# A change to a kernel

A Trainium2 kernel in raw Bass. Each change is traced through the code before it is run; then its result is given, and at the end why.

## The inputs

From the reference program:

~~~python
D_MODEL = 1024
BATCH = 1
SEQ = 512
DEPTH = 2
DEC_BATCH = 1
DEC_SEQ = 256
PAST_LEN = 128
GRID_W = 64
HEAD_DIM = 64
ROPE_THETA = 10000.0
NORM_EPS = 1e-6
Q_BLOCK = 128
A_Q_HEADS = 4
A_KV_HEADS = 2
CONV_CH = 256
CONV_WIDTH = 31
C_Q_HEADS = 4
C_KV_HEADS = 2
WINDOW = 128
GLA_HEADS = 4
GLA_DK = 64
GLA_DV = 64
GLA_RANK = 16
GLA_TAU = 16.0
GLA_CHUNK = 64
N_BRANCH = 4
BRANCH_W = 256
N_EXPERTS = 16
EXPERT_FF = 1024
EC_CAPACITY = 2
PLE_DIM = 256
A_COLS = (A_Q_HEADS + 2 * A_KV_HEADS) * HEAD_DIM
B_COLS = 2 * CONV_CH
C_COLS = (C_Q_HEADS + 2 * C_KV_HEADS) * HEAD_DIM
D_COLS = GLA_HEADS * (2 * GLA_DK + 2 * GLA_DV) + 2 * GLA_RANK
G_COLS = N_BRANCH * D_MODEL
IN_COLS = A_COLS + B_COLS + C_COLS + D_COLS + G_COLS
kernel_name = 'hybrid_parallel_encoder_ec_moe'
F32 = jnp.float32
~~~

The reference program's inputs, by name, type and shape:

~~~text
x_prompt: float32 [1, 512, 1024]
x_sample: float32 [1, 256, 1024]
p_prompt: float32 [2, 1, 512, 256]
p_sample: float32 [2, 1, 256, 256]
norm_mix: float32 [2, 1024]
w_in: float32 [2, 1024, 6688]
qk_norm: float32 [2, 2, 64]
sink_logit: float32 [2, 4]
conv_dw: float32 [2, 31, 256]
conv_dw_b: float32 [2, 256]
conv_ln_g: float32 [2, 256]
conv_ln_b: float32 [2, 256]
gla_w2: float32 [2, 2, 16, 256]
gla_b2: float32 [2, 2, 256]
gla_norm: float32 [2, 64]
w_branch: float32 [2, 4, 256, 1024]
w_out: float32 [2, 1024, 1024]
norm_ffn: float32 [2, 1024]
w_router: float32 [2, 1024, 16]
w_gate_e: float32 [2, 16, 1024, 1024]
w_up_e: float32 [2, 16, 1024, 1024]
w_down_e: float32 [2, 16, 1024, 1024]
norm_ple: float32 [2, 1024]
w_ple_gate: float32 [2, 1024, 1024]
w_ple_proj: float32 [2, 256, 1024]
norm_final: float32 [1024]
~~~

## The kernel

This version passes the check below. Parts that the changes do not touch are left out, as marked.

~~~python
from contextlib import ExitStack
import concourse.bass as bass
from concourse import mybir
import numpy as np
F32 = mybir.dt.float32
F32R = mybir.dt.float32r
I32 = mybir.dt.int32
U32 = mybir.dt.uint32
ALU = mybir.AluOpType
ACT = mybir.ActivationFunctionType
AX = mybir.AxisListType
DEPTH, D, SEQ, DEC = 2, 1024, 512, 256
TOK = SEQ + DEC
NT = TOK // 128
GROUPS = [(0, SEQ // 128), (SEQ // 128, NT)]
TILE_GROUP = [GROUPS[0]] * (SEQ // 128) + [GROUPS[1]] * (DEC // 128)
KT = D // 128
HD = 64
EPS = 1e-6
UC = 2592
IN_COLS = UC + 4 * D
# ... lines 22 to 24 left out
NE, CAPP, CAPS = 16, 2 * SEQ // 16, 2 * DEC // 16
CAP = CAPP + CAPS
# ... lines 27 to 37 left out
S_P = S_E + ES * NE
# ... lines 39 to 41 left out
LAND = [(R_E[j] + ES * NE // RING + (j < 8)) * 16 for j in range(RING)]
RAW, SPLIT = 8, 4
NF, FRAW, FSPLIT = NB * D // 128, 3, 2
F_ROPE, F_Z, F_ATT, F_CONV, F_GLA, F_SCAN, F_GLB, F_TAIL = 0, 5, 7, 16, 18, 24, 25, 31
NTAP = 8
F_UNITS = [n for n in range(48) if n >= 16 or n % 4 == 0]
T_N0, T_G, T_P, T_N1 = 0, 12, 24, 30
# ... lines 49 to 55 stand in the diff
AD_P, ADPL = 12, 24
K_ID = 0
K_WM = 128
K_CUM = K_WM + 384
K_IND = K_CUM + 6 * 128
K_GM = K_IND + 2
# ... lines 62 to 69 stand in the diff
    c[:, K_WM + 256:K_WM + 384] = np.where(i[None, :] <= i[:, None], 0, -1e30)
    same = (i[:, None] // 64) == (i[None, :] // 64)
    j, q = i[:, None], i[None, :]
# ... lines 73 to 77 left out
    for n, m in enumerate(mats):
        c[:, K_CUM + n * 128:K_CUM + (n + 1) * 128] = np.asarray(m, np.float32) / 16
# ... lines 80 to 85 left out
    def tables(pos, dim):
        inv = np.float32(10000.0) ** (-np.arange(0, dim, 2, dtype=np.float32) / np.float32(dim))
        a = pos.astype(np.float32)[:, None] * inv[None, :]
        return np.cos(a), np.sin(a)
    s = np.arange(SEQ)
# ... lines 91 to 93 left out
    ca = np.concatenate([rc, rc, cc, cc], 1)
    sa = np.concatenate([-rs, rs, -cs, cs], 1)
    cp = np.concatenate([tc, tc], 1)
    sp = np.concatenate([-ts, ts], 1)
# ... lines 98 to 100 left out
def build(nc, x_p, x_s, p_p, p_s, norm_mix, w_in, qk_norm, sink, conv_w, conv_b, ln_g, ln_b, gla_w2, gla_b2,
          gla_norm, w_branch, w_out, norm_ffn, w_router, w_gate, w_up, w_down, norm_ple, w_pg, w_pp,
          norm_final, consts, y_p, y_s):
    ctx = ExitStack()
    with ctx:
        def sb(name, shape, dt=F32):
            return ctx.enter_context(nc.sbuf_tensor(name, shape, dt))
        def sem(name):
            return ctx.enter_context(nc.semaphore(name))
        x_d = nc.dram_tensor("x_res", [TOK, D], F32).ap()
        g_d = nc.dram_tensor("gate_logits", [NF, 128, TOK], F32).ap()
        h2_d = nc.dram_tensor("h2_rows", [TOK, D], F32).ap()
        cst = sb("cst", [128, K_N])
# ... lines 114 to 122 left out
        wr = sb("wr", [128, KT, NE])
# ... lines 124 to 141 left out
        M0 = U0 + (NT * UC * 4 + 31) // 32 * 32
        MIX = 45568
        END = M0 + MIX + TOK * 4
        fence = sb("fence", [128, (END - base) // 4])
        assert nc.sbuf_base <= nc.sbuf_usable_end
        def at(name, shape, off, dt=F32):
            return nc.alloc_sbuf_tensor_at(name, shape, dt, offset=off)
        raw = [at(f"raw{i}", [128, 1024], R0 + i * 4096) for i in range(RAW)]
        raw += [at(f"raw{RAW + i}", [128, 1024], H0 + i * 4096) for i in range(RING - RAW)]
        hT = [at(f"hT{n}", [128, KT, TOK], H0 + n * KT * TOK * 4, F32R) for n in range(2)]
        merged = at("merged", [128, KT, TOK], H0 + KT * TOK * 4)
        u = at("u", [128, NT, UC], U0)
        rows = at("rows", [128, NT, D], U0)
        gain = at("gain", [128, D], U0 + NT * D * 4)
        pp = at("pp", [128, NT, D], U0 + (NT * D + D) * 4)
        xnb = at("xnb", [128, 2, D], U0 + (2 * NT * D + D) * 4)
        prow = at("prow", [128, NT, PLE], U0 + (2 * NT * D + D) * 4)
        h2b = pp
        h2t = [raw[4 + n][:].rearrange("p (k n) -> p k n", n=128) for n in range(4)]
        gsig = at("gsig", [128, NT, 512], M0 + 4 * 8192)
        whi = [at(f"whi{n}", [128, 1024], M0 + n * 4096, F32R) for n in range(SPLIT)]
        wlo = [at(f"wlo{n}", [128, 1024], M0 + (SPLIT + n) * 4096, F32R) for n in range(SPLIT)]
        oT = [at(f"oT{n}", [128, 2, TOK], M0 + 4 * 8192 + n * 2 * TOK * 4, F32R) for n in range(2)]
        ur = at("ur", [128, NT, UC], U0, F32R)
        ublk = u[:, :, 0:2048].rearrange("p t (b h n) -> p t b h n", h=2, n=256)
        urblk = ur[:, :, 0:2048].rearrange("p t (b h n) -> p t b h n", h=2, n=256)
        gates0 = at("gates0", [128, NB, NT, 128], M0 + 4 * 8192)
        gates = (gates0, u[:, :, 2048:2560].rearrange("p t (i n) -> p i t n", n=128))
        fhi = [at(f"fhi{n}", [128, KT, 128], R0 + (4 + 2 * n) * 4096, F32R) for n in range(FSPLIT)]
        flo = [at(f"flo{n}", [128, KT, 128], R0 + (5 + 2 * n) * 4096, F32R) for n in range(FSPLIT)]
        fout = [raw[3][:, 0:TOK], at("fout1", [128, TOK], M0 + MIX)[:]]
        e_at = [H0 + 4 * 4096, H0 + 2 * KT * TOK * 4]
        def moe(name, shape, dt=F32):
            n = 4
            for v in shape[1:]:
                n *= v
            off = e_at[0]
            e_at[0] = (off + n + 31) // 32 * 32
            assert e_at[0] <= e_at[1]
            return at(name, shape, off, dt)
        xe = moe("xe", [CAP, D])
# ... lines 183 to 189 stand in the diff
        lsm = moe("lsm", [128, NT])
        scores = moe("scores", [64 + NE, DEC])
        upper = moe("upper", [NE, 2, CAPP])
# ... lines 193 to 200 stand in the diff
        top = moe("top", [64 + NE, CAPP])
        topi = moe("topi", [64 + NE, CAPP], U32)
        m_at = [M0]
        def mix(name, shape, dt=F32):
# ... lines 205 to 209 left out
            assert m_at[0] <= M0 + MIX, name
            return at(name, shape, off, dt)
# ... lines 212 to 251 left out
        m_at[0] = M0
        la = at("la", [128, NT, 512], M0 + 4 * 8192)
# ... lines 254 to 258 left out
        BOTH = m_at[0] - M0
# ... lines 260 to 262 left out
        w3 = at("w3", [98, 512], M0 + BOTH, F32R)
        assert m_at[0] <= M0 + 4 * 8192
        PS = ctx.enter_context(nc.psum_tensor("PS", [128, 8, 512], F32))
# ... lines 266 to 271 left out
        s_xin = [sem(f"s_xin{i}") for i in range(NT)]
# ... lines 273 to 282 left out
        s_thi = sem("s_thi")
        s_tlo = sem("s_tlo")
        s_acc = sem("s_acc")
        s_ea = sem("s_ea")
# ... lines 287 to 339 left out
        s_ga = sem("s_ga")
        s_sil = sem("s_sil")
        s_hid = sem("s_hid")
# ... lines 343 to 349 stand in the diff
        w_out_f = w_out.rearrange("l k n -> (l k) n")
        wg_f = w_gate.rearrange("l e k n -> (l e k) n")
        wu_f = w_up.rearrange("l e k n -> (l e k) n")
# ... lines 353 to 364 left out
        def branch_bank(k):
            kind, m = T_UNITS[k]
            return PS[:, (4, 3, 5)[m] if kind == "D" else 3, :].rearrange("p (k n) -> p k n", n=256)
# ... lines 368 to 377 left out
        P_DVE, P_ACT = 3, 9
        def pp_bank(n):
            return (1, 4, 5)[n % 3]
# ... lines 381 to 387 stand in the diff
            return {F_Z + 1: 2, F_CONV + 1: 4}.get(f, 6)
        def gate_evicted(l, f):
# ... lines 390 to 392 left out
        def wait_alone(eng, sem_, value):
            value = eng.to_reg(value)
            eng.wait_ge(s_cst, 16)
            eng.wait_ge(sem_, value)
        def accumulated(eng, chunks, step_, t):
            if t < NT - 1:
                eng.wait_ge(s_acc, chunks * (NT - 1) + (t + 1))
            else:
                eng.wait_ge(s_used, step_ + (1 + SPLIT))
        @block.sync
        def _(sp):
            def fetch(j, src, r0, nk, c0, n):
                sp.dma_start(cols(raw[j], nk, n),
                             src[bass.ds(r0, nk * 128), :][:, bass.ds(c0, n)].rearrange("(k p) n -> p k n", p=128)
# ... lines 407 to 410 left out
            def load_x(t, l=0):
                src = x_d[t * 128:(t + 1) * 128, :]
                if l == 0:
                    src = x_p[0, t * 128:(t + 1) * 128, :] if t < 4 else x_s[0, (t - 4) * 128:(t - 3) * 128, :]
                sp.dma_start(rows[:, t, :], src).then_inc(s_xin[t], 16)
            load_x(0)
            sp.dma_start(gain[:], norm_mix[0:1, :].broadcast_to([128, D])).then_inc(s_id, 16)
            sp.dma_start(cst[:, 0:128], consts[:, 0:128]).then_inc(s_id, 16)
            for l in range(DEPTH):
                for ck in range(NCH):
                    for j in range(4):
                        load(l * SPL + ck * 4 + j, ck % 2 * 4 + j, w_in_f, l * D + j * 256, 2, ck * CW, CW)
                        if l == 0 and ck == 0 and j == 0:
                            load_x(1)
                    if l == 0 and ck == 0:
                        for t in range(2, NT):
                            load_x(t)
                        sp.dma_start(cst[:, 128:K_N], consts[:, 128:K_N]).then_inc(s_cst, 16)
                def load_gate(f):
# ... lines 430 to 433 left out
                    sp.dma_start(raw[f % FRAW][:].rearrange("p (k n) -> p k n", n=128),
                                 w_in_f[bass.ds(l * D, D), UC + f % NB * D + f // NB * 128:UC + f % NB * D + f // NB * 128 + 128]
                                 .rearrange("(k p) n -> p k n", p=128)).then_inc(s_fraw[f % FRAW], 16)
                def load_branch(g):
                    sp.wait_ge(s_lo, l * SPL + (S_G + g + 1))
                    sp.dma_start(raw[g][:].rearrange("p (k n) -> p k n", n=128),
                                 w_br_f[bass.ds(l * (NB * 256), NB * 256), g * 128:(g + 1) * 128]
# ... lines 441 to 469 left out
                for g in range(2, 10):
                    if g < 8:
                        load_gates(g)
                    if g >= 2:
                        j = g - 2
                        load(l * SPL + (S_O + j), j, w_out_f, l * D + (j % 4) * 256, 2, (j // 4) * 512, 512)
# ... lines 476 to 480 left out
                for n, (src, t0, nt) in enumerate(((p_p, 0, 4), (p_s, 4, 2))):
                    sp.dma_start(prow[:, t0:t0 + nt, :],
                                 src.rearrange("l a s d -> (l a s) d")[bass.ds(l * (nt * 128), nt * 128), :]
                                 .rearrange("(t p) d -> p t d", p=128)).then_inc(s_pin, 16)
# ... lines 485 to 488 left out
                def expert(e, s):
                    if s < 16:
                        fetch(s % RING, (wg_f, wu_f)[s // 4 % 2], l * (NE * D) + e * D + s % 4 * 256, 2, s // 8 * 512, 512)
                    else:
                        j = s - 16
                        fetch(s % RING, wd_f, l * (NE * FF) + e * FF + (j // 4 * 512 + j % 2 * 256), 2, j // 2 % 2 * 512, 512)
# ... lines 495 to 504 left out
                store_row(NT - 1)
                for s in range(1, 4):
# ... lines 507 to 515 stand in the diff
                with sp.Fori(0, NE - 1) as e:
# ... lines 517 to 528 stand in the diff
                sp.dma_start(dst, rows[:, t, :]).then_inc(s_yo, 16)
            sp.wait_ge(s_yo, 16 * NT)
        @block.gpsimd
        def _(pool):
            def wait(s, value):
                if isinstance(value, int):
                    pool.wait_ge(s, value)
                else:
                    wait_alone(pool, s, value)
            def load_gain(row):
                pool.dma_start(gain[:], row.broadcast_to([128, D])).then_inc(s_gain, 16)
            def store_x(ed):
                for t in range(NT):
                    wait(s_ed, ed + (t + 1))
                    pool.dma_start(x_d[t * 128:(t + 1) * 128, :], rows[:, t, :]).then_inc(s_xst[t], 16)
            def stored(n):
                for t in range(NT):
                    wait(s_xst[t], n * 16)
# ... lines 547 to 551 left out
            for l in range(DEPTH):
                wait(s_ea, l * AAPL + 6 + 6)
                for k in range(2):
                    src = qk_norm.rearrange("l k d -> l (k d)")[bass.ds(l, 1), k * HD:(k + 1) * HD]
                    for h in ((0, 1, 2, 3) if k == 0 else (4, 5)):
                        pool.dma_start(gqk[:, h, :], src.broadcast_to([128, HD])).then_inc(s_small, 16)
                pool.dma_start(sink_b[:], sink[bass.ds(l, 1), :].broadcast_to([128, 4])).then_inc(s_small, 16)
                pool.dma_start(cw[:], conv_w.rearrange("l c w -> (l c) w")[bass.ds(l * 256, 256), :]
                               .rearrange("(h p) w -> p h w", p=128)).then_inc(s_small, 16)
                pool.dma_start(cb[:], conv_b.rearrange("l (c o) -> (l c) o", o=1)[bass.ds(l * 256, 256), :]
                               .rearrange("(h p) o -> p (h o)", p=128), allow_slow_non_contiguous=True).then_inc(s_small, 16)
                pool.dma_start(lng[:], ln_g[bass.ds(l, 1), :].broadcast_to([128, 256])).then_inc(s_small, 16)
                pool.dma_start(lnb[:], ln_b[bass.ds(l, 1), :].broadcast_to([128, 256])).then_inc(s_small, 16)
                pool.dma_start(gng[:], gla_norm[bass.ds(l, 1), :].broadcast_to([128, HD])).then_inc(s_small, 16)
                for k in range(3):
                    for n in range(2):
                        pool.dma_start(w2b[32 * k + 16 * n:32 * k + 16 * n + 16, 256 * n:256 * n + 256],
                                       gla_w2.rearrange("l n r c -> (l n r) c")[bass.ds(l * 32 + n * 16, 16), :]
                                       ).then_inc(s_small, 16)
                pool.dma_start(w2b[96:98, :], gla_b2.rearrange("l n c -> l (n c)")[bass.ds(l, 1), :]
                               .broadcast_to([2, 512])).then_inc(s_small, 16)
                pool.dma_start(wr[:], w_router.rearrange("l k n -> (l k) n")[bass.ds(l * D, D), :]
                               .rearrange("(k p) n -> p k n", p=128)).then_inc(s_small, 16)
                NSM = 20 * 16
                wait(s_small, l * NSM + NSM)
                wait(s_cst, 16)
                nc.gpsimd.tensor_scalar(gqk[:, 4:6, :], gqk[:, 4:6, :], 8.0, None, ALU.mult)
                nc.gpsimd.tensor_scalar(gng[:], gng[:], 8.0, None, ALU.mult).then_inc(s_smallx, 1)
                wait(s_ea, l * AAPL + 36 + 6)
                for t in range(NT):
# ... lines 582 to 593 left out
                    if t >= 2:
                        wait(s_tC, l * NT + t - 1)
                    nc.gpsimd.tensor_tensor(rC[:, t % 2], twice(c1), twice(c2), ALU.add)
                    pool.drain().then_inc(s_rC, 1)
                wait(s_tA, l * NT + NT)
                wait(s_tC, l * NT + NT)
                nc.gpsimd.memset(zT[:], 0.0).then_inc(s_zpad, 1)
                wait(s_ob, l * NT + NT)
# ... lines 602 to 605 left out
                for g in range(8):
                    G = gates[g % 2]
                    wait(s_gm[0], l * 8 + g + 1)
                    wait(s_gm[1], l * 8 + g + 1)
                    nc.gpsimd.tensor_tensor(G[:, 0], G[:, 0], G[:, 1], ALU.add).then_inc(s_ga1, 1)
                    pool.drain()
                    wait(s_gm[2], l * 8 + g + 1)
                    nc.gpsimd.tensor_tensor(G[:, 0], G[:, 0], G[:, 2], ALU.add).then_inc(s_ga2, 1)
                    pool.drain()
                    wait(s_gm[3], l * 8 + g + 1)
                    nc.gpsimd.tensor_tensor(merged[:, g, :].rearrange("p (t n) -> p t n", n=128), G[:, 0], G[:, 3],
                                            ALU.add).then_inc(s_mg, 1)
                wait(s_mg, l * 8 + 8)
                wait(s_used, l * SPL + (S_O + SPLIT))
                load_gain(norm_ffn[bass.ds(l, 1), :])
                store_x(l * ADPL + 6 + 6)
                wait(s_xn, l * 18 + 12)
                load_gain(norm_ple[bass.ds(l, 1), :])
                nc.gpsimd.memset(scores[:], -1.0).then_inc(s_scz, 1)
                stored(l * 2 + 1)
                for t in range(NT):
                    wait(s_h2[t], l * 16 + 16)
# ... lines 628 to 646 stand in the diff
                    store_x(l * ADPL + AD_P + 6 + 6)
                else:
                    load_gain(norm_final.rearrange("(a d) -> a d", a=1))
        @block.scalar
        def _(act):
            A = nc.scalar.activation
            act.drain().then_inc(s_thi, 2)
            act.drain().then_inc(s_ea, 6)
# ... lines 655 to 674 left out
            def mean_square(t):
                A(xnb[:, t % 2, :], rows[:, t, :], ACT.Square, scale=1.0 / 32, accum_out=ms[:, t:t + 1])
# ... lines 677 to 695 left out
            def u_out(l, ck, t):
# ... lines 697 to 707 left out
                A(u[:, t, ck * CW:(ck + 1) * CW], PS[:, t, 0:CW], ACT.Copy).then_inc(s_ea, 1)
            warm(ACT.Sqrt)
            for t in range(2):
                act.wait_ge(s_xin[t], 16)
# ... lines 712 to 718 left out
            for t in range(2, 3):
                act.wait_ge(s_xin[t], 16)
                norm_square(0, T_N0, t)
                root(t)
            act.wait_ge(s_xin[3], 16)
            norm_square(0, T_N0, 3)
            root(3)
            for l in range(DEPTH):
                norm_hi(l, T_N0, 2)
                if l == 0:
                    act.wait_ge(s_xin[4], 16)
# ... lines 730 to 732 left out
                if l == 0:
                    act.wait_ge(s_xin[5], 16)
# ... lines 735 to 922 left out
                def p_out(n):
                    p_done(act, l, n)
                    act.wait_ge(s_h2[n % 6], l * 16 + 16)
                    A(pp[:, n % 6, n // 6 * 512:n // 6 * 512 + 512], PS[:, pp_bank(n), :], ACT.Copy).then_inc(s_pp1, 1)
# ... lines 927 to 931 left out
                    p_out(n)
                for c in range(2):
# ... lines 934 to 940 stand in the diff
                        if s in (3, 11):
                            c = s // 8
                            act.wait_ge(s_used, done)
                            A(sil[:, c * 512:(c + 1) * 512], PS[0:CAP, c, :], ACT.Silu).then_inc(s_sil, 1)
                        if s == 11:
# ... lines 946 to 966 stand in the diff
                    norm_hi(l, T_N2, t)
                    if t + 2 < NT:
                        act.wait_ge(s_xin[t + 2], (2 * l + 3) * 16)
                        norm_square(l, T_N2, t + 2)
                        root(t + 2)
                def gate(c, t):
# ... lines 973 to 975 left out
                    A(gsig[:, t, :], PS[:, t, :], ACT.Sigmoid).then_inc(s_ea, 1)
# ... lines 977 to 986 left out
                last = l == DEPTH - 1
                def squared(t):
                    act.wait_ge(s_ed, l * ADPL + (AD_P + 6 + t + 1 + 6))
                    if last:
# ... lines 991 to 998 left out
                if last:
# ... lines 1000 to 1019 left out
        def _(dve):
            V = nc.vector
            dve.drain().then_inc(s_lo, RAW)
            dve.drain().then_inc(s_tlo, 2)
# ... lines 1024 to 1032 left out
            def t_lo(j, dst, src, hi_part):
                dve.wait_ge(s_thi, j + 1 + 2)
                V.tensor_tensor(dst, src, hi_part.bitcast(F32), ALU.subtract).then_inc(s_tlo, 1)
# ... lines 1036 to 1073 left out
            for l in range(DEPTH):
# ... lines 1075 to 1079 left out
                for ck in range(NCH):
                    for n in range(4 if ck else 0):
                        lo(l * SPL + ck * 4 + n, (ck % 2) * 4 + n, 2 * CW)
                    if ck == 1:
                        dve.wait_ge(s_ea, l * AAPL + 6 + 6)
# ... lines 1085 to 1100 left out
                dve.wait_ge(s_ea, l * AAPL + 36 + 6)
# ... lines 1102 to 1145 left out
                def tap(n):
                    k, c = n // 2, n % 2
                    z = zT[:, c, k:k + AW]
                    if k == 0:
                        V.tensor_scalar(zacc[:, c, :], z, cw[:, c, 0:1], cb[:, c:c + 1], ALU.mult,
                                        ALU.add).then_inc(s_conv, 1)
                    else:
                        dve.wait_ge(s_conv, l * (2 * CONVW) + n - 1)
                        V.scalar_tensor_tensor(zacc[:, c, :], z, cw[:, c, k:k + 1], zacc[:, c, :], ALU.mult,
                                               ALU.add).then_inc(s_conv, 1)
                for k in range(NTAP):
                    tap(k)
                for n in range(51):
                    if n < 48:
# ... lines 1160 to 1164 left out
                        else:
# ... lines 1166 to 1172 left out
                            if h == 3:
                                dve.drain()
                                V.tensor_tensor(sk[:, 4 * t:4 * t + 4], nm[:, n - 3:n + 1], sink_b[:],
                                                ALU.add).then_inc(s_sk, 1)
# ... lines 1177 to 1214 left out
                for t in range(NT):
# ... lines 1216 to 1222 left out
                    V.tensor_tensor(zn[:, t % 2, :], zn[:, t % 2, :], lnb[:], ALU.add).then_inc(s_zn, 1)
# ... lines 1224 to 1292 left out
                for n in range(NT + 1):
# ... lines 1294 to 1321 left out
                    if n >= 1:
                        V.tensor_tensor(osq[:], u[:, m, QD:QD + 256], u[:, m, QD:QD + 256], ALU.mult)
                        dve.drain()
                        V.tensor_reduce(oss[:, m, :], heads(osq[:]), AX.X, ALU.add)
# ... lines 1326 to 1355 left out
                def out_evac(c, t):
                    accumulated(dve, l * CPL + (C_O + c), l * SPL + (S_O + 4 * c + 3), t)
                    if c == 0:
                        dve.wait_ge(s_xin[t], (2 * l + 2) * 16)
                    r = rows[:, t, c * 512:(c + 1) * 512]
                    V.tensor_tensor(r, r, PS[:, t, :], ALU.add).then_inc(s_ed, 1)
                def o_lo(j):
                    lo(l * SPL + (S_O + j), j, 1024 if j < 8 else 512)
# ... lines 1364 to 1370 stand in the diff
                p_lo(l, 1)
                o_lo(6)
                p_lo(l, 2)
# ... lines 1374 to 1387 left out
                for n in range(P_DVE):
                    p_out(n)
                dve.wait_ge(s_rt, l * NT + NT)
                pr = PS[:, 0, 0:NT * NE].rearrange("p (t e) -> p t e", e=NE)
                V.tensor_reduce(lmx[:], pr, AX.X, ALU.max)
                dve.drain()
                V.tensor_tensor(lg[:], pr, bc(lmx[:], NE), ALU.subtract).then_inc(s_lm, 1)
                dve.wait_ge(s_le, l + 1)
                V.tensor_reduce(lsm[:], lg[:], AX.X, ALU.add)
# ... lines 1397 to 1399 left out
                V.tensor_tensor(lg[:], lg[:], bc(lmx[:], NE), ALU.mult).then_inc(s_af, 1)
                dve.wait_ge(s_aft, l + 1)
                dve.wait_ge(s_scz, l + 1)
                for h in range(2):
                    V.tensor_copy(scores[32 * h:32 * h + NE, :], PS[0:NE, 3, h * DEC:(h + 1) * DEC])
                V.tensor_copy(scores[64:64 + NE, :], PS[0:NE, 2, 0:DEC])
# ... lines 1406 to 1414 left out
                V.tensor_copy(upper[:, 1, :], top[32:32 + NE, ::-1])
                V.tensor_scalar(upper[:, 0, :], topi[32:32 + NE, ::-1], float(DEC), None, ALU.add)
                V.tensor_copy(lower[:], topi[0:NE, :])
                V.tensor_scalar(pick[:, 0, CAPP:CAP], topi[64:64 + NE, 0:CAPS], float(SEQ), None, ALU.add)
                V.tensor_copy(pick[:, 1, CAPP:CAP], top[64:64 + NE, 0:CAPS])
                dve.drain()
                V.tensor_tensor(first[:], top[0:NE, :], upper[:, 1, :], ALU.is_ge)
                V.tensor_tensor(pick[:, 1, 0:CAPP], top[0:NE, :], upper[:, 1, :], ALU.max)
                V.tensor_copy(pick[:, 0, 0:CAPP], upper[:, 0, :])
                dve.drain()
                V.copy_predicated(pick[:, 0, 0:CAPP], first[:].bitcast(I32), lower[:])
                dve.drain().then_inc(s_pick, 1)
# ... lines 1427 to 1433 stand in the diff
                for c in range(2):
                    k = slice(4 * c, 4 * c + 4)
# ... lines 1436 to 1442 stand in the diff
                            c = s // 8
                            dve.wait_ge(s_used, l * SPL + e * ES + (S_E + s + 1 + SPLIT))
                            dve.wait_ge(s_sil, l * 32 + e * 2 + (c + 1))
                            h = sil[:, c * 512:(c + 1) * 512]
                            V.tensor_tensor(h, h, PS[0:CAP, 2 + c, :], ALU.mult).then_inc(s_hid, 1)
                        if s == 11:
# ... lines 1449 to 1459 stand in the diff
                    norm_lo(l, T_N2, t)
                    if t + 2 < NT:
                        norm_out(l, 2, t + 2)
                def gated(c, t):
                    dve.wait_ge(s_ea, l * AAPL + (AA_P + 6 * c + t + 1 + 6))
                    if 6 * c + t >= P_DVE:
                        dve.wait_ge(s_pp1, l * P_ACT + 6 * c + t - P_DVE + 1)
                    V.tensor_tensor(gsig[:, t, :], gsig[:, t, :], pp[:, t, c * 512:(c + 1) * 512], ALU.mult)
                    dve.drain()
                    r = rows[:, t, c * 512:(c + 1) * 512]
                    V.tensor_tensor(r, r, gsig[:, t, :], ALU.add).then_inc(s_ed, 1)
# ... lines 1471 to 1478 left out
                last = l == DEPTH - 1
                def next_norm(t):
                    if last:
                        normalise(DEPTH * 3, DEPTH * 18, t, rows[:, t, :])
# ... lines 1483 to 1488 left out
                if last:
# ... lines 1490 to 1504 left out
        def _(pe):
# ... lines 1506 to 1508 left out
            def transposes(j, b, blocks, free, np_=128, w=128):
                sm_, v = free
                pe.wait_ge(sm_, v)
                for n, x in enumerate(blocks):
                    m = nc.tensor.transpose(PS[:, 6 + b, n * np_:(n + 1) * np_], x, ident[0:np_, 0:np_])
                m.then_inc(s_tp, 1)
            def norm_t(l, n, j0, t, src, plain=False):
                pe.wait_ge(s_xn, l * 18 + (n * 6 + t + 1))
                for c in range(2):
# ... lines 1518 to 1520 left out
                    else:
                        free = (s_tlo, l * TLL + lo_count(j - 2) + 2)
# ... lines 1523 to 1563 left out
            for l in range(DEPTH):
# ... lines 1565 to 1574 left out
                pe.wait_ge(s_ea, l * AAPL + 36 + 6)
# ... lines 1576 to 1654 left out
                def branch_transposes(k):
                    if k < 9:
                        pe.wait_ge(s_tlo, l * TLL + (T_G + k + 2))
# ... lines 1658 to 1788 left out
                for g in range(8):
                    pe.wait_ge(s_lo, l * SPL + (S_G + g + 1 + RAW))
                    w = [x[g % SPLIT][:].rearrange("p (k n) -> p k n", n=128) for x in (whi, wlo)]
                    for i in range(NB):
                        if g >= 1:
                            pe.wait_ge(s_gm[i], l * 8 + g)
                        elif i < 3:
                            pe.wait_ge(s_tlo, l * TLL + (T_G + (9, 11, 12)[i] + 2))
# ... lines 1797 to 1803 left out
                def p_t(t):
                    transposes(None, t % 2, [prow[:, t, k * 128:(k + 1) * 128] for k in range(2)],
                               (s_tlo, l * TLL + lo_count(T_P + t - 2) + 2))
                def p_product(n):
                    c, t = n // 6, n % 6
                    if n in (0, 6):
                        pe.wait_ge(s_lo, l * SPL + (S_PP + 2 * c + 2 + RAW))
# ... lines 1811 to 1817 stand in the diff
                    for k in range(2):
                        m = product(PS[:, pp_bank(n), :], (oT[0][:, k, s], oT[1][:, k, s]),
                                    (whi[2 * c + k][:, 0:512], wlo[2 * c + k][:, 0:512]), k == 0, k == 1)
# ... lines 1821 to 1827 stand in the diff
                         release)
                def out_tile(t):
                    for j in range(5, 8):
                        out_step(j, [t], t == NT - 1)
                def router(t):
                    pe.wait_ge(s_thi, l * TPL + (T_N1 + 2 * t + 2 + 2))
                    for k in range(KT):
                        mm = nc.tensor.matmul(PS[:, 0, t * NE:(t + 1) * NE], h2t[t % 4][:, k, :],
# ... lines 1836 to 1838 left out
                    norm_t(l, 1, T_N1, t, h2b[:, t, :], True)
                for j in range(5):
                    if j < 4:
# ... lines 1842 to 1848 stand in the diff
                        p_t(j)
                p_t(5)
                out_tile(0)
# ... lines 1852 to 1857 left out
                pe.wait_ge(s_tlo, l * TLL + lo_count(T_P + 5) + 2)
# ... lines 1859 to 1866 left out
                for t in range(NT):
                    b, o = (3, t) if t < 4 else (2, t - 4)
                    mm = nc.tensor.transpose(PS[0:NE, b, o * 128:(o + 1) * 128], lg[:, t, :], ident)
# ... lines 1870 to 1872 left out
                wait_alone(pe, s_pick, l + 1)
                for n in range(2):
                    mm = nc.tensor.transpose(PS[0:CAP, 0, n * NE:(n + 1) * NE], pick[:, n, :], ident[0:NE, 0:NE])
# ... lines 1876 to 1882 stand in the diff
                               (s_thi, l * TPL + (T_E + c - 1 + 2)), CAP)
                def expert_steps(e, s0, n, bank, x, k0, first, last):
                    for j in range(n):
                        pe.wait_ge(s_lo, l * SPL + e * ES + (S_E + s0 + j + 1 + RAW))
                        w = [cols(x_[(s0 + j) % SPLIT], 2, 512) for x_ in (whi, wlo)]
                        for k in range(2):
                            kk = k0 + 2 * j + k
                            m = product(PS[0:CAP, bank, :], (x[0][:, kk, :], x[1][:, kk, :]), (w[0][:, k, :], w[1][:, k, :]),
# ... lines 1891 to 1897 stand in the diff
                        expert_steps(e, 8 * c, 4, c, xeT, 0, True, True)
                        if c == 1:
                            pe.wait_ge(s_hid, l * 32 + e * 2 + 1)
                            transposes(None, 0, [sil[:, k * 128:(k + 1) * 128] for k in range(4)], (s_tlo, tl), CAP)
                        expert_steps(e, 8 * c + 4, 4, 2 + c, xeT, 0, True, True)
                    pe.wait_ge(s_tlo, tl + 1)
                    expert_steps(e, 16, 2, 4, hidT, 0, True, False)
# ... lines 1905 to 1918 stand in the diff
                    pe.wait_ge(*normed(l, T_N2, t))
                    chunk(l * SPL + S_P, 512, g_free(0), [t], t == NT - 1)
                    if t + 2 < NT:
                        norm_t(l, 2, T_N2, t + 2, xnb[:, t % 2, :])
# ... lines 1923 to 1939 left out
def kernel(**inputs):
# ... lines 1941 to 1944 left out
    for name in _NAMES:
        a = np.asarray(inputs[name])
        if name == "conv_dw":
            a = a.transpose(0, 2, 1)
        arrays[f"in_{name}"] = np.ascontiguousarray(a)
# ... lines 1950 to 1952 left out
    for n, s in (("out_prompt", SEQ), ("out_sample", DEC)):
        args.append(nc.dram_tensor(n, [1, s, D], F32, kind="ExternalOutput").ap())
# ... lines 1955 to 1957 left out
~~~

## The check

Each version is built for the chip and then run in the instruction-level simulator with its race detector on. The run must end, and the outputs must be finite and agree with the reference within bounds. A version can fail by a data race, a semaphore race, a deadlock, NaN or inf, wrong values, a read of memory that it has not written, or a refusal by the build. The simulator fills memory that was never written with NaN and refuses most reads of bytes that still belong to an earlier tile.

## Change 1, to the kernel above

~~~diff
--- before.py
+++ after.py
@@ -49,7 +49,7 @@
 T_UNITS = [("AB", 0), ("AB", 1), ("C", 0), ("AB", 2), ("AB", 3), ("C", 1), ("AB", 4), ("AB", 5), ("C", 2),
            ("D", 0), ("D", 1), ("D", 2)]
 T_E = T_N1 + 12
-T_N2 = T_E + 4 * NE + 2
+T_N2 = T_E + 4 * NE
 TPL = T_N2 + 12
 C_O, C_P, CPL = 6, 8, 10
 AA_P, AAPL = 36, 48
@@ -62,8 +62,12 @@
 K_RA = K_GM + 512
 K_RC = K_RA + 2 * 4 * HD
 K_N = K_RC + 2 * 4 * HD
+NBK = 2
+K_TOK = K_N
+K_ALL = K_TOK + NBK * 128
 def shape_constants():
-    c = np.zeros((128, K_N), np.float32)
+    c = np.zeros((128, K_ALL), np.float32)
+    c[:, K_TOK:K_ALL] = np.arange(NBK * 128)
     i = np.arange(128)
     c[:, K_ID:K_ID + 128] = np.eye(128)
     c[:, K_WM:K_WM + 128] = np.where(i[None, :] >= i[:, None], 0, -1e30)
@@ -183,7 +187,9 @@
         xeT = [moe(f"xeT{n}", [128, KT, CAP], F32R) for n in range(2)]
         sil = moe("sil", [CAP, FF])
         hidT = [moe(f"hidT{n}", [128, KT, CAP], F32R) for n in range(2)]
-        ye = moe("ye", [CAP, D])
+        ye = at("ye", [CAP, D], M0 + 4 * 8192 + 4 * 2048)
+        token = moe("token", [CAP, NBK * 128])
+        hot = moe("hot", [CAP, NBK * 128])
         e_at[:] = [M0 + 4 * 8192 + NT * 512 * 4, END]
         lg = moe("lg", [128, NT, NE])
         lmx = moe("lmx", [128, NT])
@@ -193,8 +199,9 @@
         lower = moe("lower", [NE, CAPP])
         first = moe("first", [NE, CAPP])
         pick = moe("pick", [NE, 2, CAP])
-        idxT = moe("idxT", [CAP, NE + 1], U32)
+        idxT = moe("idxT", [CAP, NE], U32)
         gateT = moe("gateT", [CAP, NE])
+        idx_l = moe("idx_l", [CAP, 1])
         idx_g = moe("idx_g", [CAP, 1], U32)
         idx_s = moe("idx_s", [CAP, 1], U32)
         e_at[:] = [U0 + (2 * NT * D + 3 * D) * 4, M0]
@@ -343,7 +350,7 @@
         s_y = sem("s_y")
         s_sca = sem("s_sca")
         s_pin = sem("s_pin")
-        s_ppm, s_pp0, s_pp1 = sem("s_ppm"), sem("s_pp0"), sem("s_pp1")
+        s_unit, s_taken, s_pp1 = sem("s_unit"), sem("s_taken"), sem("s_pp1")
         s_yo = sem("s_yo")
         w_in_f = w_in.rearrange("l k n -> (l k) n")
         w_br_f = w_branch.rearrange("l b k n -> (l b k) n")
@@ -381,7 +388,7 @@
         def p_done(eng, l, n):
             c, t = n // 6, n % 6
             if t < NT - 1:
-                eng.wait_ge(s_ppm, (2 * l + c) * (NT - 1) + t + 1)
+                eng.wait_ge(s_unit, l * (2 * (NT - 1) + 2 * NBK) + c * (NT - 1) + t + 1)
             else:
                 eng.wait_ge(s_used, l * SPL + S_PP + 2 * c + 2 + SPLIT)
         def gate_bank(f):
@@ -507,9 +514,10 @@
                     sp.wait_ge(s_lo, l * SPL + (S_PP + s + 1 + RAW))
                     expert(0, s)
                 sp.wait_ge(s_rt, l * NT + NT)
+                sp.dma_start(token[:], consts[0:CAP, K_TOK:K_ALL]).then_inc(s_pin, 16)
                 for s in range(4, RAW):
                     expert(0, s)
-                sp.wait_ge(s_ga, l * (17 * 16) + 16)
+                sp.wait_ge(s_ga, l * (16 * 16) + 16)
                 for s in range(RING, ES):
                     sp.wait_ge(s_lo, l * SPL + (S_E + s - RING + 1 + RAW))
                     expert(0, s)
@@ -517,12 +525,21 @@
                     for s in range(ES):
                         sp.wait_ge(s_lo, l * SPL + e * ES + (S_E + ES + s - RING + 1 + RAW))
                         expert(e + 1, s)
-                for j in range(8):
+                def load_pg(j):
                     sp.wait_ge(s_lo, l * SPL + (S_P + j - RING + 1 + RAW))
                     fetch(j, wpg_f, l * D + j % 4 * 256, 2, j // 4 * 512, 512)
+                def reload(t):
+                    sp.dma_start(rows[:, t, :], x_d[t * 128:(t + 1) * 128, :]).then_inc(s_xin[t], 16)
+                for j in range(4):
+                    load_pg(j)
+                sp.wait_ge(s_sca, l * 256 + 240)
+                for t in range(NBK):
+                    reload(t)
+                for j in range(4, 8):
+                    load_pg(j)
                 sp.wait_ge(s_sca, l * 256 + 256)
-                for t in range(NT):
-                    sp.dma_start(rows[:, t, :], x_d[t * 128:(t + 1) * 128, :]).then_inc(s_xin[t], 16)
+                for t in range(NBK, NT):
+                    reload(t)
             for t in range(NT):
                 sp.wait_ge(s_xn, DEPTH * 18 + t + 1)
                 dst = y_p[0, t * 128:(t + 1) * 128, :] if t < 4 else y_s[0, (t - 4) * 128:(t - 3) * 128, :]
@@ -628,19 +645,27 @@
                 wait(s_idx, l + 1)
                 pool.indirect_dma_start(out=xe[:], out_offset=None, in_=h2_d,
                                         in_offset=bass.IndirectOffsetOnAxis(ap=idxT[:, 0:1], axis=0)).then_inc(s_ga, 16)
-                with pool.Fori(0, NE) as e:
+                def add_rows(e):
+                    wait(s_y, l * 32 + e * 2 + 2)
+                    pool.indirect_dma_start(out=x_d, out_offset=bass.IndirectOffsetOnAxis(ap=idx_s[:, 0:1], axis=0),
+                                            in_=ye[:], in_offset=None, compute_op=ALU.add).then_inc(s_sca, 16)
+                with pool.Fori(0, NE - 1) as e:
                     nc.gpsimd.tensor_copy(idx_s[:], idxT[:, bass.ds(e, 1)])
                     wait(s_tp, l * TPL + e * 4 + (T_E + 2))
-                    wait(s_ga, l * (17 * 16) + e * 16 + 16)
+                    wait(s_ga, l * (16 * 16) + e * 16 + 16)
                     nc.gpsimd.tensor_copy(idx_g[:], idxT[:, bass.ds(e + 1, 1)])
                     pool.drain()
                     pool.indirect_dma_start(out=xe[:], out_offset=None, in_=h2_d,
                                             in_offset=bass.IndirectOffsetOnAxis(ap=idx_g[:, 0:1], axis=0)
                                             ).then_inc(s_ga, 16)
-                    wait(s_y, l * 32 + e * 2 + 2)
-                    pool.indirect_dma_start(out=x_d, out_offset=bass.IndirectOffsetOnAxis(ap=idx_s[:, 0:1], axis=0),
-                                            in_=ye[:], in_offset=None, compute_op=ALU.add).then_inc(s_sca, 16)
+                    add_rows(e)
                     wait(s_sca, l * 256 + e * 16 + 16)
+                nc.gpsimd.tensor_copy(idx_s[:], idxT[:, NE - 1:NE])
+                pool.drain()
+                for t in range(NBK):
+                    wait(s_xin[t], (2 * l + 3) * 16)
+                add_rows(NE - 1)
+                wait(s_sca, l * 256 + 256)
                 wait(s_xn, l * 18 + 18)
                 if l < DEPTH - 1:
                     load_gain(norm_mix[l + 1:l + 2, :])
@@ -934,7 +959,7 @@
                     t_hi(l * TPL + (T_E + c), xeT[0][:, 4 * c:4 * c + 4, :], tbank(c, 4, CAP))
                 e_hi(2)
                 e_hi(3)
-                with act.Fori(0, NE) as e:
+                def expert_act(e, last):
                     for s in range(ES):
                         done = l * SPL + e * ES + (S_E + s + 1 + SPLIT)
                         j = l * TPL + e * 4 + (T_E + 2)
@@ -946,21 +971,26 @@
                             t_hi(j, hidT[0][:, 0:4, :], tbank(0, 4, CAP))
                         if s == 17:
                             t_hi(j + 1, hidT[0][:, 4:8, :], tbank(1, 4, CAP))
-                        if s == 19:
+                        if s == 19 and not last:
                             t_hi(j + 2, xeT[0][:, 0:4, :], tbank(0, 4, CAP))
-                        if s == 21:
+                        if s == 21 and not last:
                             t_hi(j + 3, xeT[0][:, 4:8, :], tbank(1, 4, CAP))
                         if s in (21, 23):
                             c = (s - 21) // 2
+                            if last:
+                                act.wait_ge(s_sca, l * 256 + 240)
                             wait_alone(act, s_used, done)
                             A(ye[:, c * 512:(c + 1) * 512], PS[0:CAP, 4 + c, :], ACT.Copy,
-                              scale=gateT[:, bass.ds(e, 1)]).then_inc(s_y, 1)
+                              scale=gateT[:, NE - 1:NE] if last else gateT[:, bass.ds(e, 1)]).then_inc(s_y, 1)
                         n = (s + 4) % RING
                         hi_part(l * SPL + e * ES + (S_E + s + 4), n, 1024,
                                 l * LAND[n] + e * 32 + (R_E[n] * 16 + 16 + (s + 4) // RING * 16))
+                with act.Fori(0, NE - 1) as e:
+                    expert_act(e, False)
+                expert_act(NE - 1, True)
                 warm(ACT.Sqrt)
-                for t in range(2):
-                    act.wait_ge(s_xin[t], (2 * l + 3) * 16)
+                for t in range(NBK):
+                    act.wait_ge(s_taken, l * (P_DVE + NBK) + P_DVE + t + 1)
                     norm_square(l, T_N2, t)
                     root(t)
                 for t in range(NT):
@@ -1364,7 +1394,7 @@
                 def p_out(n):
                     p_done(dve, l, n)
                     dve.wait_ge(s_h2[n], l * 16 + 16)
-                    V.tensor_copy(pp[:, n, 0:512], PS[:, pp_bank(n), :]).then_inc(s_pp0, 1)
+                    V.tensor_copy(pp[:, n, 0:512], PS[:, pp_bank(n), :]).then_inc(s_taken, 1)
                 o_lo(4)
                 o_lo(5)
                 p_lo(l, 0)
@@ -1427,7 +1457,7 @@
                 dve.wait_ge(s_pickt, l + 1)
                 V.tensor_copy(idxT[:, 0:NE], PS[0:CAP, 0, 0:NE])
                 dve.drain().then_inc(s_idx, 1)
-                V.tensor_copy(idxT[:, NE:NE + 1], PS[0:CAP, 0, 0:1])
+                V.tensor_copy(idx_l[:], PS[0:CAP, 0, NE - 1:NE])
                 V.tensor_copy(gateT[:], PS[0:CAP, 0, NE:2 * NE])
                 for n in range(2):
                     lo(l * SPL + (S_E + n), n, 1024, RING)
@@ -1436,7 +1466,14 @@
                     t_lo(l * TPL + (T_E + c), xeT[1][:, k, :], tbank(c, 4, CAP), xeT[0][:, k, :])
                 for n in range(2, 4):
                     lo(l * SPL + (S_E + n), n, 1024, RING)
-                with dve.Fori(0, NE) as e:
+                def add_back(t):
+                    dve.wait_ge(s_xin[t], (2 * l + 3) * 16)
+                    for c in range(2):
+                        dve.wait_ge(s_unit, l * (2 * (NT - 1) + 2 * NBK) + 2 * (NT - 1) + 2 * t + c + 1)
+                        r = rows[:, t, c * 512:(c + 1) * 512]
+                        m = V.tensor_tensor(r, r, PS[:, 2 * t + c, :], ALU.add)
+                    m.then_inc(s_taken, 1)
+                def expert_dve(e, last):
                     for s in range(ES):
                         j = l * TPL + e * 4 + (T_E + 2)
                         if s in (7, 15):
@@ -1449,11 +1486,21 @@
                             t_lo(j, hidT[1][:, 0:4, :], tbank(0, 4, CAP), hidT[0][:, 0:4, :])
                         if s == 17:
                             t_lo(j + 1, hidT[1][:, 4:8, :], tbank(1, 4, CAP), hidT[0][:, 4:8, :])
-                        if s == 19:
+                        if s == 19 and not last:
                             t_lo(j + 2, xeT[1][:, 0:4, :], tbank(0, 4, CAP), xeT[0][:, 0:4, :])
-                        if s == 21:
+                        if s == 12 and last:
+                            dve.wait_ge(s_pin, l * 48 + 48)
+                            V.tensor_scalar(hot[:], token[:], idx_l[:, 0:1], None, ALU.is_equal)
+                        if s == 21 and not last:
                             t_lo(j + 3, xeT[1][:, 4:8, :], tbank(1, 4, CAP), xeT[0][:, 4:8, :])
+                        if s == 23 and last:
+                            add_back(0)
                         lo(l * SPL + e * ES + (S_E + s + 4), s + 4, 1024, RING)
+                with dve.Fori(0, NE - 1) as e:
+                    expert_dve(e, False)
+                expert_dve(NE - 1, True)
+                for t in range(1, NBK):
+                    add_back(t)
                 norm_out(l, 2, 0)
                 norm_out(l, 2, 1)
                 for t in range(NT):
@@ -1811,7 +1858,7 @@
                     if n < 3:
                         pe.wait_ge(s_ed, l * ADPL + (6 + pp_bank(n) + 1 + 6))
                     elif n < 3 + P_DVE:
-                        pe.wait_ge(s_pp0, l * P_DVE + n - 3 + 1)
+                        pe.wait_ge(s_taken, l * (P_DVE + NBK) + n - 3 + 1)
                     else:
                         pe.wait_ge(s_pp1, l * P_ACT + n - 3 - P_DVE + 1)
                     s = slice(t * 128, (t + 1) * 128)
@@ -1821,7 +1868,7 @@
                         if t == NT - 1:
                             m.then_inc(s_used, 1)
                     if t < NT - 1:
-                        m.then_inc(s_ppm, 1)
+                        m.then_inc(s_unit, 1)
                 def out_step(j, tiles, release):
                     step(l * SPL + (S_O + j), j % 4, 512, 2 * (j % 4), tiles, j % 4 == 0, j % 4 == 3,
                          (lambda t: (s_gm[t // 2], l * 8 + 8)) if j < 4 else (lambda t: (s_ed, l * ADPL + (t + 1 + 6))),
@@ -1842,7 +1889,7 @@
                         pe.wait_ge(s_ml, l * 8 + (2 * j + 2))
                     out_step(j, range(NT), True)
                     if j == 1:
-                        pe.wait_ge(s_pin, l * 32 + 32)
+                        pe.wait_ge(s_pin, l * 48 + 32)
                         pe.wait_ge(s_gm[3], l * 8 + 8)
                         p_t(0)
                     if j >= 1:
@@ -1876,7 +1923,7 @@
                 mm.then_inc(s_pickt, 1)
                 for n in range(8, 12):
                     p_product(n)
-                pe.wait_ge(s_ga, l * (17 * 16) + 16)
+                pe.wait_ge(s_ga, l * (16 * 16) + 16)
                 pe.wait_ge(s_idx, l + 1)
                 for c in range(2):
                     transposes(None, c, [xe[:, k * 128:(k + 1) * 128] for k in range(4 * c, 4 * c + 4)],
@@ -1891,7 +1938,7 @@
                                         first and j == 0 and k == 0, last and j == n - 1 and k == 1)
                         m.then_inc(s_used, 1)
                 pe.wait_ge(s_pp1, l * P_ACT + P_ACT)
-                with pe.Fori(0, NE) as e:
+                def expert_pe(e, last):
                     tl = l * TLL + e * 4 + (T_E - 12 + 2 + 2)
                     pe.wait_ge(s_tlo, tl)
                     for c in range(2):
@@ -1905,14 +1952,28 @@
                     pe.wait_ge(s_hid, l * 32 + e * 2 + 2)
                     transposes(None, 1, [sil[:, k * 128:(k + 1) * 128] for k in range(4, 8)], (s_tlo, tl), CAP)
                     expert_steps(e, 18, 2, 5, hidT, 0, True, False)
-                    pe.wait_ge(s_ga, l * (17 * 16) + e * 16 + 32)
-                    transposes(None, 0, [xe[:, k * 128:(k + 1) * 128] for k in range(4)], (s_tlo, tl + 1), CAP)
+                    if not last:
+                        pe.wait_ge(s_ga, l * (16 * 16) + e * 16 + 32)
+                        transposes(None, 0, [xe[:, k * 128:(k + 1) * 128] for k in range(4)], (s_tlo, tl + 1), CAP)
                     pe.wait_ge(s_tlo, tl + 2)
                     expert_steps(e, 20, 2, 4, hidT, 4, False, True)
-                    transposes(None, 1, [xe[:, k * 128:(k + 1) * 128] for k in range(4, 8)], (s_tlo, tl + 2), CAP)
+                    if not last:
+                        transposes(None, 1, [xe[:, k * 128:(k + 1) * 128] for k in range(4, 8)], (s_tlo, tl + 2), CAP)
                     expert_steps(e, 22, 2, 5, hidT, 4, False, True)
+                with pe.Fori(0, NE - 1) as e:
+                    expert_pe(e, False)
+                expert_pe(NE - 1, True)
+                def back(t, c):
+                    pe.wait_ge(s_y, l * 32 + 30 + c + 1)
+                    nc.tensor.matmul(PS[:, 2 * t + c, :], hot[:, t * 128:(t + 1) * 128], ye[:, c * 512:(c + 1) * 512],
+                                     start=True, stop=True).then_inc(s_unit, 1)
+                for t in range(NBK):
+                    for c in range(2):
+                        back(t, c)
                 def g_free(c):
-                    return lambda t: (s_ea, l * AAPL + (AA_P + 6 * (c - 1) + t + 1 + 6))
+                    if c == 0:
+                        return lambda t: (s_taken, l * (P_DVE + NBK) + P_DVE + min(t // 2 + 1, NBK))
+                    return lambda t: (s_ea, l * AAPL + (AA_P + t + 1 + 6))
                 for t in range(2):
                     norm_t(l, 2, T_N2, t, xnb[:, t, :])
                 for t in range(NT):
~~~

### Trace

1. Hunks in order.
- T_N2 drops the +2. `K_TOK`, `K_ALL` and `NBK = 2` are new; consts gains 256 columns of 0..255.
- `ye` moves to M0+4*8192+8192. `token` and `hot`, [96,256] each, take its old place. `idxT` loses a column and `idx_l` [96,1] is new.
- `s_ppm` becomes `s_unit` (14 per layer) and `s_pp0` becomes `s_taken` (5 per layer).
- SP: token load on `s_pin`; `s_ga` stride 256; `load_pg` and `reload` split around `s_sca` 240.
- Pool: loop of 15, last scatter peeled behind `s_xin[0..1]`.
- ACT: last expert peeled, with an `s_sca` wait before `ye`; the norm waits on `s_taken`.
- DVE: `idx_l`, `hot`, `add_back`, peel. PE: peel, `back` into banks 0..3, new `g_free(0)`.

2. Space. The H region starts at H0+16384: xe ends at 20480, xeT at 26624, sil at 30720, hidT at 36864, token at 37888 and hot at 38912, against a limit of 49152. The small region starts at M0+45056 and ends at M0+45568+3072 = M0+48640, giving 3584 bytes. Contents: 384+32+32+1024+512+256+256+768 = 3264; idxT 64, gateT 64, idx_l 32, idx_g 32, idx_s 32 give 3488. It fits. `ye` covers M0+40960..45056 and ends where that region begins.

3. Transpose counts. T_E has 2 initial xe transposes. Experts 0..14 add 4 each (60) and expert 15 adds only the two of `sil`. The sum is 64 = 4*NE, the new T_N2. Parity is unchanged, so banks 6 and 7 still alternate. In the last expert `tl+2` is the lo of its second hidden transpose, which is produced at s == 17. `TLL` and `lo_count` are left out; nothing is concluded from their text.

4. `s_ga`. One initial gather plus e = 0..14 gives 16 gathers, 256 per layer. Pool at e = 14 waits l*256+240 and issues the 16th gather from column 15; PE at e = 14 waits l*256+256. The last expert neither gathers nor transposes xe. The counts meet.

5. `s_pin`. Layer 0: two prow loads reach 32, PE waits 32, and the token load reaches 48. Could the token increments satisfy PE's wait early? SP issues it after `s_rt` reaches l*6+6, which PE raises after its own `s_pin` wait, so no. Layer 1: 80, then 96, against l*48+32 and l*48+48.

6. Token bytes lie in `merged`/`hT[1]`, block 4. Are the output projection's reads over? `s_rt` rises on router matmuls; tile 5's router needs the row tile that the out steps produce, and the Trainium skill's tensor engine page has matmuls completing in program order. The reads are done. At the other end, norm 2 rewrites `hT[1]` through `norm_lo`, which follows PE transposes issued after all four `back` matmuls. Both ends are ordered.

7. `hot`. `V.tensor_scalar(hot[:], token[:], idx_l[:, 0:1], None, ALU.is_equal)` has fp32 SBUF operands at partition 0 and an fp32 pointer scalar. `idx_l` is written with no drain behind it, and the Trainium skill (VectorE: DVE Perf Modes) warns that a same-engine read can be stale. Here later DVE `lo` increments reach PE, PE raises `s_used`, and DVE waits `s_used` at s = 7 before s = 12, so the write is ordered. PE's read of `hot` has no direct wait; step 23 of expert 15 needs the `lo` issued at DVE s = 19, later than s = 12 in DVE order. That wait covers it.

8. `ye` reuse. In the loop, gather e+1 is issued only after scatter e-1 completed, and PE waits for the gather before steps 20 and 21; ACT's `s_used` wait inherits that. The last expert loses the gather, so scatter 14 might still read `ye`. `act.wait_ge(s_sca, l * 256 + 240)` stands in front of both halves and replaces the lost order.

9. `ye` against its new neighbours. It overlaps `oT[1]` (M0+38912..45056) and `gsig[:, 4:6]`. `oT` is last read by `p_product(11)`, before expert 0 on PE, and ACT's first `ye` write waits `s_used` from step 21. For `gsig[:, 4]`, ACT first passes `s_xin[4]` in `norm_square(l, T_N2, 4)`, and that reload follows SP's `s_sca` 256, the full completion of the last scatter. PE's `back` reads precede the chunks that feed the gate. No overlap in time.

10. DRAM. `reload(0)` and `reload(1)` read x_d after 240, that is 15 complete scatters. The 16th scatter may touch rows 0..255, but Pool waits `s_xin[0]` and `s_xin[1]` at (2l+3)*16 first. Its stray additions there are not read back: rows are completed on chip and stored later. Tiles 2..5 reload after 256. Nobody can mistake the 240 mark, since scatter 15 is issued only after ACT's `s_y` and SP's reloads. `idx_s` is rewritten after the loop's last `s_sca` wait and drained.

11. Values. `hot` columns t*128..+127 as lhsT [96,128] and `ye` [96,512] give [128,512]: one bank, K = 96. Row p receives `ye` of the slot whose index is t*128+p. Indices of 256 and above match nothing. Indices of one expert are distinct, and the gate is already in `ye` through `gateT[:, NE-1:NE]`. `idx_l` comes from PS column 15, index half. The sum equals the scatter's.

12. `s_unit`: products bring l*14+10, and `back` (0,0),(0,1),(1,0),(1,1) make 11..14; `add_back` waits 10+2t+c+1. `s_taken`: 3 copies then 2 adds; PE n = 3..5 waits l*5+1..3, ACT waits l*5+4 and +5. Layer 1 starts at 14 and 5. All match.

13. Banks. `back` writes 0..3. ACT's `sil` reads of 0 and 1, and DVE's reads of 2 and 3, end before `s_hid` = l*32+32, which PE waited for. Chunk t = 0,1 wait s_taken +4; t = 2..5 wait +5. Banks 4 and 5 were read by ACT for `ye`, and `back(0,1)` waited `s_y` l*32+32. No conflict remains.

14. Cycle hunt around `add_back(0)` at DVE s = 23, ahead of P step 3's lo. It needs `back(0,1)`, hence ACT s = 23, hence `s_used` of step 23, whose lo was issued at s = 19. ACT at s = 20..22 needs P loads 0..2; SP's pg 0..3 wait only on lo of expert 15 steps 12..15. The reload needs `s_sca` 240, fed by expert 14. pg 4..7 need lo of steps up to 19. Pool's last scatter needs `s_xin` and `s_y`, both reached. No cycle forms.

15. Norm 2. ACT reads rows 0 and 1 after `s_taken`; tiles 2..5 keep `s_xin`. DVE's `norm_out` of tiles 0 and 1 reads rows that it added itself; its waits are left out. `norm_out` builds on ACT's root, which came after `s_taken`.

16. The consts declaration is left out; `shape_constants` itself has K_ALL columns. The printed lines show no fault. Riskiest is the last expert's `ye` against scatter 14, closed by `act.wait_ge(s_sca, l * 256 + 240)`. The forecast is that the version should pass.

Verdict before the run: it passes the check (chance of passing: 82 in 100).

### Result

The version passed the check. It also gave the right result on a Trainium2 chip.

## Why change 1 passed

A near version failed with a data race:

~~~text
RaceCondition: Single-core race (core 0)
WRITE(hT1_62) without proper synchronization with prior op READ(ye_94) that updates s_sca to 256, but this WRITE only waited on s_sca >= 240. The prior op is SDMA packets on SWDGE queue 0 (qPoolDynamic) engines 0,1,2,3,4,5,6,7,8,9,10,11,12,13,14,15 (#59 on engine 0).
Prior Instruction I-1442 :  PL DMACopy out=[dt.float32@x_res_set:[[1024, 768], [1, 1024]]] in=[dt.float32@ye_94_set:[[1024, 96], [1, 1024]], dt.uint32@idx_s_109_set:[[1, 96], [1, 1]], R[Pool_last_index_1440]] queue=qPoolDynamic mode=Copy oob_is_err=True cce_op=AluOpType.add single_packet=False ant_dge_precooked=False  update:S[s_sca]+=16
[cut]
~~~

From that version to this one:

~~~diff
--- before.py
+++ after.py
@@ -188,5 +188,5 @@
         sil = moe("sil", [CAP, FF])
         hidT = [moe(f"hidT{n}", [128, KT, CAP], F32R) for n in range(2)]
-        ye = moe("ye", [CAP, D])
+        ye = at("ye", [CAP, D], M0 + 4 * 8192 + 4 * 2048)
         token = moe("token", [CAP, NBK * 128])
         hot = moe("hot", [CAP, NBK * 128])
~~~

The riskiest place is `ye` under the last scatter. `reload(0)` and `reload(1)` go out at `s_sca` l*256+240, so norm 2 of tile 0 can write `hT[1]` while that scatter, counted only at l*256+256, still reads `ye`.

The line that keeps this right is `ye = at("ye", [CAP, D], M0 + 4 * 8192 + 4 * 2048)`. It puts `ye` on M0+40960..45056, the bytes of `gsig[:, 4:6]`. ACT reaches the gate only after the norm loop passed `s_xin[4]`, whose reload follows `sp.wait_ge(s_sca, l * 256 + 256)`.

With `moe("ye", [CAP, D])`, `ye` lay at H0+36864..40960, inside `hT[1]` (H0+24576..49152). The message names that pair: a WRITE of `hT1_62` that had waited only for `s_sca` >= 240, against the READ of `ye_94` by the adding DMA that raises `s_sca` to 256. The writer is unnamed; it is likely `norm_lo` of tile 0.

The rule comes from the message and the Trainium skill's "DMA: Bandwidth & Descriptors": a count short of the DMA's full completion count does not free its source. The near version on a chip: not run.

The trace in hindsight. Step 9 decided it: it places `ye` on `oT[1]` and `gsig[:, 4:6]` and closes the latter by `s_xin[4]` behind `s_sca` 256. Step 8 closes the other side, scatter 14 against the new `ye` writes, by the added wait for l*256+240. Step 6 covers `token` and `hot`, which do stay in `hT[1]`, since the last reader of `hot` is PE, that of `token` is DVE, and the scatter reads neither. The recounts hold: 3488 of 3584 bytes, 64 transposes, 256 on `s_ga`, 14 on `s_unit`, 5 on `s_taken`. Step 16 ranks scatter 14 as riskiest, while the near failure was the last scatter. Steps 3, 15 and 16 touch left-out lines (`lo_count`, `norm_out`, the consts declaration); the pass settles those for the simulator and the reported chip run.

To carry over. When reloads are released before the last DMA of a series has completed, list every buffer that this DMA still reads. Check that each later writer of those bytes waits for the full final count, not the earlier one.
